# A change to a kernel

A Trainium2 kernel in raw Bass. Each change is traced through the code before it is run; then its result is given, and at the end why.

## The inputs

From the reference program:

~~~python
D_MODEL = 2048
BATCH = 1
SEQ = 256
DEPTH = 1
CHUNK = 64
MIX_WIDTH = D_MODEL
ATT_WIDTH = MIX_WIDTH // 2
HG_WIDTH = MIX_WIDTH - ATT_WIDTH
ATT_HEAD_DIM = 128
ATT_HEADS = ATT_WIDTH // ATT_HEAD_DIM
ATT_LEFT_CHUNKS = 8
ATT_BAND = ATT_LEFT_CHUNKS + 1
MAX_REL = 128
HG_EXPAND = 128
HG_HEADS = HG_WIDTH // HG_EXPAND
HG_KDIM = HG_EXPAND
HG_FDIM = HG_HEADS * HG_KDIM
HG_VDIM = HG_WIDTH // HG_HEADS
IN_SPLITS = (ATT_WIDTH, ATT_WIDTH, ATT_WIDTH, ATT_WIDTH, HG_FDIM, HG_FDIM, HG_WIDTH, HG_WIDTH)
IN_COLS = sum(IN_SPLITS)
EPS = 1e-6
MEM_LEN = 256
D_MIX = D_MODEL
POOL_WIDTH = D_MIX // 4
POOL_WINDOWS = (2, 4, 8, 16)
POOL_GROUPS = len(POOL_WINDOWS)
POOL_GROUP_DIM = POOL_WIDTH // POOL_GROUPS
MLA_V_DIM = 128
MLA_HEADS = (D_MIX // 2) // MLA_V_DIM
MLA_NOPE_DIM = 128
MLA_ROPE_DIM = 64
MLA_QK_DIM = MLA_NOPE_DIM + MLA_ROPE_DIM
Q_LORA_RANK = 512
KV_LORA_RANK = 256
X_HEADS = 4
X_WIDTH = D_MIX // 4
X_HEAD_DIM = X_WIDTH // X_HEADS
D_FF = 5632
CONV_WIDTH = 3
def setup_inputs(seed=0):
    out = dict(first_inputs(seed))
    for name, value in second_inputs(seed + 1).items():
        if name != "x":
            out[name + "_2"] = value
    return out
def setup_inputs(seed=0):
    import zlib
    import numpy as np
    out = dict(_drawn_inputs(seed))
    spreads = {}
    factors = {'b_ada': 5.239,
     'q_norm_g': 8.0,
     'k_norm_g': 8.0,
     'lower_bounds': 2.669,
     'g_mix_2': 6.189,
     'g_q_lat_2': 8.0,
     'g_kv_lat_2': 8.0,
     'g_q_mla_2': 8.0,
     'g_k_mla_2': 8.0,
     'g_mem_2': 8.0,
     'g_q_x_2': 8.0,
     'g_k_x_2': 8.0,
     'g_ffn_2': 4.256,
     'conv_b_2': 27.995}
    for name, (base, spread) in spreads.items():
        noise = np.random.default_rng([zlib.crc32(name.encode()), seed]).standard_normal(out[name].shape)
        drawn = base * np.exp(spread * noise) if base else spread * noise
        out[name] = __import__('jax').numpy.asarray(drawn.astype(out[name].dtype))
    for name, factor in factors.items():
        out[name] = (out[name] * factor).astype(out[name].dtype)
    return out
~~~

## The kernel

This version passes the check below. Parts that the changes do not touch are left out, as marked.

~~~python
from collections import deque
from contextlib import ExitStack
import concourse.bass as bass
import numpy as np
from concourse import mybir
F32 = mybir.dt.float32
F32R = mybir.dt.float32r
U8 = mybir.dt.uint8
ALU = mybir.AluOpType
ACT = mybir.ActivationFunctionType
AX = mybir.AxisListType
P = 128
T = 256
D = 2048
KT = D // P
FF = 5632
FT = FF // P
EPS = 1e-6
NEG = -1e30
HEADS = 8
RAW = 4
HALF = 1024
WS = 4
CST = {}
VEC = {}
def _layout(table, sizes):
    at = 0
    for name, n in sizes:
        table[name] = (at, at + n)
        at += n
    return at
NCST = _layout(CST, [("ident", 128), ("rot", 128), ("causal", 128), ("cos", 256), ("sin", 256),
                     ("reset", 256), ("count", 64)])
NVEC = _layout(VEC, [("norm_g", 16), ("b_ada", 48), ("g_mix", 16), ("g_ffn", 16), ("g_mem", 16),
# ... lines 35 to 37 left out
LEVELS = [0, 1, 2, 4, 8, 16, 32, 64]
def plan():
    def s_tile(w, cols, kts=KT):
        return [(w, kt, cols) for kt in range(kts)]
    out = []
    def stat(w, c):
        out.append(("s", w, s_tile(w, (c,))))
    def mov(w, c):
        for q in range(4):
            out.append(("m", w, [(w, 4 * q + k, (c + 128 * j,)) for k in range(4) for j in range(4)]))
    def ada(part, kt):
        out.append(("a", (part, kt), None))
# ... lines 50 to 94 left out
        both = [(qu, k, (192 * h,)) for h in hs for k in range(4)]
        halves += [both[:8], both[8:]]
        halves.append([(qu, k, (384 * j + 128, 384 * j + 320)) for j in (2 * g, 2 * g + 1) for k in range(4)])
    def tile_halves(c):
        t = s_tile("w_in_2", (c,))
        return [t[:8], t[8:]]
# ... lines 101 to 119 left out
    def __init__(self, sems):
        self.sems = sems
        self.count = dict.fromkeys(sems, 0)
        self.queue = {e: [] for e in ("pe", "act", "dve", "pool", "sp")}
        self.seen = {e: {} for e in self.queue}
# ... lines 125 to 137 left out
    def op(self, eng, fn, after, mark=True):
        w = self.waits(eng, after)
        got = None
        if mark:
            self.count[eng] += 1
            got = (eng, self.count[eng])
        self.queue[eng].append((w, fn, self.sems[eng] if mark else None, 1))
        return got
    def dma(self, sem, fn, after, eng="sp"):
        w = self.waits(eng, after)
        self.count[sem] += 16
        self.queue[eng].append((w, fn, self.sems[sem], 16))
        return (sem, self.count[sem])
    def now(self):
        return [(e, self.count[e]) for e in ("pe", "act", "dve", "pool") if self.count[e]]
    def emit(self, name, eng):
        for w, fn, sem, by in self.queue[name]:
            for s, v in w:
                eng.wait_ge(self.sems[s], v)
            ins = fn(eng)
            if sem is not None:
                ins.then_inc(sem, by)
class Slots:
    def __init__(self, aps, busy=None):
        self.aps = aps
        self.busy = [list(busy or []) for _ in aps]
        self.at = 0
    def take(self):
        i = self.at
        self.at = (i + 1) % len(self.aps)
        return i, self.aps[i], self.busy[i]
    def done(self, i, *toks):
        self.busy[i] = list(toks)
def program(nc, wts, ada, xT, memT, cb, cst, vec, msk, wpool, dt, out):
    with ExitStack() as ctx:
        at = [nc.sbuf_base + (-nc.sbuf_base) % 32]
        slab = ctx.enter_context(nc.sbuf_tensor("slab", [P, (nc.sbuf_top - at[0]) // 4 - 8], F32))
        def sb(name, shape, dtype=F32, size=4):
            t = nc.alloc_sbuf_tensor_at(name, shape, dtype, offset=at[0])
            at[0] += int(np.prod(shape[1:])) * size
            at[0] += (-at[0]) % 32
            return t
# ... lines 180 to 189 left out
        cols = sb("cols", [P, 160])
        early = nc.alloc_sbuf_tensor_at("early", [P, 4096], F32, offset=at[0])
        hB = sb("hB", [P, KT, 512], F32R)
        NW = (nc.sbuf_top - 64 - at[0]) // 4
        NW = min(NW, 13700)
        work = sb("work", [P, NW])
        ps = [ctx.enter_context(nc.psum_tensor(f"ps{i}", [P, 512], F32)) for i in range(8)]
        names = ["pe", "act", "dve", "pool", "const", "xin", "min", "cin", "dtin", "out"] + [f"raw{i}" for i in range(RAW)]
        F = Flow({n: ctx.enter_context(nc.semaphore(f"s_{n}")) for n in names})
        def c_(name):
            a, b = CST[name]
            return cs[:, a:b]
        def v_(name, i=0):
            a, _ = VEC[name]
            return vs[:, a + i:a + i + 1]
        def act(o, i, f, *after, **kw):
            return F.op("act", lambda e: e.activation(o, i, f, **kw), after)
        def tt(o, a, b, op, *after, eng="dve"):
            return F.op(eng, lambda e: e.tensor_tensor(o, a, b, op), after)
        def ts(o, a, s1, s2, op0, op1, *after, eng="dve"):
            if op1 is None:
                return F.op(eng, lambda e: e.tensor_scalar(o, a, s1, None, op0), after)
            return F.op(eng, lambda e: e.tensor_scalar(o, a, s1, s2, op0, op1), after)
        def stt(o, a, s, b, op0, op1, *after):
            return F.op("dve", lambda e: e.scalar_tensor_tensor(out=o, in0=a, scalar=s, in1=b, op0=op0, op1=op1), after)
        def recip(o, a, *after):
            return F.op("dve", lambda e: e.reciprocal(o, a), after)
        def copy(o, a, *after):
            return F.op("dve", lambda e: e.tensor_copy(o, a), after)
        def mm(o, l, r, start, stop, *after, mark=False):
            return F.op("pe", lambda e: e.matmul(o, l, r, start=start, stop=stop), after, mark)
        def tr(o, i, *after, mark=False):
            return F.op("pe", lambda e: e.transpose(o, i, c_("ident")), after, mark)
        bank_free = [[] for _ in range(8)]
        k_const = None
        for dst, src in ((cs, cst), (vs, vec), (wp, wpool)):
            k_const = F.dma("const", (lambda d, s: lambda e: e.dma_start(d[:], s))(dst, src), [])
        k_ones = F.op("dve", lambda e: e.memset(ones[:], 1.0), [])
        def carve(at, *shape, of=None):
            n = int(np.prod(shape))
            assert at + n <= (NW if of is None else 4096), (at, n)
            ap = (work if of is None else of)[:, at:at + n]
            if len(shape) == 2:
                ap = ap.rearrange("p (a b) -> p a b", a=shape[0])
            if len(shape) == 3:
                ap = ap.rearrange("p (a b c) -> p a b c", a=shape[0], b=shape[1])
            return ap, at + n
        NE = 3
# ... lines 238 to 241 left out
        kx, at0 = carve(at0, 4, T)
        vx, at0 = carve(at0, 2, 512)
        base = at0
        k = F.dma("const", lambda e: e.dma_start(kx, msk.rearrange("p (a b) -> p a b", b=T)), [])
        k_const = k
        k_mask = copy(mk[:].rearrange("p a b -> p (a b)"), kx.rearrange("p a b -> p (a b)"), k)
        def rstd(dst, t1, t2, ss, n, *after):
            k = act(t1, ss, ACT.Copy, *after, scale=1.0 / n, bias=EPS)
            k_sum = k
            k = act(t2, t1, ACT.Ln, k)
            k = act(dst, t2, ACT.Exp, k, scale=-0.5)
            k1 = tt(t2, dst, dst, ALU.mult, k)
            k1 = stt(t2, t2, -0.5, t1, ALU.mult, ALU.mult, k1)
            k1 = stt(dst, t2, 1.5, dst, ALU.add, ALU.mult, k1)
            return k1, k_sum
        def split(hl, kt, src, *after):
            hi = hl[:, kt, 0:T]
            a = act(hi, src, ACT.Copy, *after)
            return tt(hl[:, kt, T:2 * T], src, hi.bitcast(F32), ALU.subtract, a, *after)
        entries = plan()
        w_at = {}
# ... lines 263 to 265 left out
        def issue(j, *after):
            kind = entries[j][0]
            src = ada[w_at[j]] if kind == "a" else wts[w_at[j]]
            r = j % RAW
            raw_dma[j] = F.dma(f"raw{r}", lambda e: e.dma_start(raw[:, r, :], src), after)
# ... lines 271 to 300 left out
        def step():
            for _ in range(2):
                turn[0] ^= 1
                lane = lanes[turn[0]]
                if lane:
                    try:
                        next(lane[0])
                    except StopIteration:
                        lane.popleft()
                    return
        def drain():
            while lanes[0] or lanes[1]:
                step()
        gb = [0]
        def gemm_bank():
            b = gb[0]
            gb[0] = (b + 1) % 4
            return b
# ... lines 319 to 334 left out
        def s_unit(blocks, hl, htok):
            s_half(blocks[:8], hl, htok)
            return s_half(blocks[8:], hl, htok)
        def s_tile(hl, htok, then, order=range(KT)):
            b = gemm_bank()
            order = list(order)
            return s_unit([(b, kt, i == 0, i == KT - 1, (lambda k: then(b, k))) for i, kt in enumerate(order)], hl, htok)
# ... lines 342 to 361 left out
        def m_unit(parts, hl, htok):
            m_half(parts[:2], hl, htok)
            return m_half(parts[2:], hl, htok)
        def m_group(hl, htok, then):
            bs = [gemm_bank(), gemm_bank()]
            for q in range(4):
                k = m_unit([(bs, 4 * q + j, q + j == 0, q == 3 and j == 3, (lambda k: then(bs, k))) for j in range(4)], hl, htok)
            return k
        def evac(b, dst, k, busy, r=None, r_tok=None):
            i, lo, was = ev.take()
            a = act(lo, ps[b][:, T:2 * T], ACT.Copy, k, was)
            v = tt(dst, ps[b][:, 0:T], lo, ALU.add, a, k, busy)
            ev.done(i, v)
            bank_free[b] = [v]
            if r is not None:
                v = tt(dst, dst, r, ALU.mult, v, r_tok)
            return v
        def sigm(e, src, scale, *after):
            k = act(e, src, ACT.Exp, *after, scale=scale)
            k = ts(e, e, 1.0, None, ALU.add, None, k)
            return recip(e, e, k)
        def head(banks, pairs, adds, vals, causal, B, then, *after):
            blocks = [(0, 0), (1, 0), (1, 1)] if causal else [(0, 0), (0, 1), (1, 0), (1, 1)]
            n0 = 1 if causal else 2
            S, X = ps[banks[0]], ps[banks[1]]
# ... lines 387 to 410 left out
            pt = B["pt"]
            k = act(pt[:, 0:n * P], X[:, 0:n * P], ACT.Copy, k, B["free"])
            bank_free[banks[1]] = [k]
            yield
            v, v_tok = vals
            k1 = mm(S[:, 0:T], v[0], pt[:, 0:T], True, False, k, v_tok, bank_free[banks[0]])
            if causal:
                k1 = mm(S[:, P:T], v[1], pt[:, T:T + P], False, True, mark=True)
            else:
                k1 = mm(S[:, 0:T], v[1], pt[:, T:2 * T], False, True, mark=True)
            used = then(S[:, 0:T], k1)
            bank_free[banks[0]] = used
            B["free"] = used + [k1]
        def head_norm(bank, src, dst, gcol, n, B, scale, *after):
            a = act(B["sq"], src, ACT.Square, *after, B["sqfree"])
            yield
            k = mm(ps[bank][:, 0:T], ones[:], B["sq"], True, True, a, k_ones, bank_free[bank], mark=True)
            r, free = rstd(B["r"], B["t1"], B["t2"], ps[bank][:, 0:T], n, k, B["sqfree"])
            bank_free[bank] = [free]
            if scale != 1.0:
                r = ts(B["r"], B["r"], scale, None, ALU.mult, None, r)
            v = stt(dst, src, gcol, B["r"], ALU.mult, ALU.mult, r, *after)
            B["sqfree"] = [v]
            B["tok"] = v
        memf, a1 = carve(base, KT, T)
        tA, a1 = carve(a1, 6, T)
        cbt, a1 = carve(a1, D)
        cb_at = a1 - D
        ce, a1 = carve(a1, D)
        k_x = F.dma("xin", lambda e: e.dma_start(xs[:], xT), [], "act")
        k_c = F.dma("cin", lambda e: e.dma_start(cbt, cb), [], "act")
        k_m = F.dma("min", lambda e: e.dma_start(memf, memT), [], "act")
        for j in range(RAW):
            issue(j)
        k = sigm(ce, cbt, -1.0, k_c)
        k_cb = tt(cbt, cbt, ce, ALU.mult, k)
        sqs = Slots([tA[:, 0, :], tA[:, 1, :]])
        def sumsq(bank, src, toks, n):
            for kt in range(n):
                i, sq, was = sqs.take()
                a = act(sq, src[:, kt, :], ACT.Square, toks, was)
                k = mm(ps[bank][:, 0:T], ones[:], sq, kt == 0, kt == n - 1, a, k_ones, bank_free[bank] if kt == 0 else None, mark=True)
                sqs.done(i, k)
            return k
        k = sumsq(4, memf, [k_m], KT)
        r_tok, free = rstd(tA[:, 2, :], tA[:, 3, :], ev.aps[0], ps[4][:, 0:T], D, k)
        bank_free[4] = [free]
        htB = [None] * KT
        for kt in range(KT):
            v = stt(memf[:, kt, :], memf[:, kt, :], v_("g_mem", kt), tA[:, 2, :], ALU.mult, ALU.mult, r_tok, k_m, k_const)
            htB[kt] = split(hB, kt, memf[:, kt, :], v)
        k = sumsq(5, xs, [k_x], KT)
        r_tok, free = rstd(tA[:, 2, :], tA[:, 3, :], ev.aps[0], ps[5][:, 0:T], D, k, htB[KT - 1])
        bank_free[5] = [free]
        rx = tA[:, 2, :]
        rx_tok = r_tok
        ev.busy[0] = [r_tok]
        hf = Slots([tA[:, 4, :], tA[:, 5, :]])
        mod = cols[:, 0:48]
        htA = [None] * KT
        gate_tok = [None] * KT
        def take_ada(which, src, k):
            part, kt = which
            o = mod[:, part * 16 + kt:part * 16 + kt + 1]
            k = F.op("dve", lambda e: e.tensor_tensor_reduce(src, src, cbt, 1.0, 0.0, ALU.mult, ALU.add, o), [k, k_cb])
            k1 = ts(o, o, v_("b_ada", part * 16 + kt), 1.0 if part == 1 else 0.0, ALU.add, ALU.add, k, k_const)
            if part == 2:
                gate_tok[kt] = k1
            if part == 1:
                scale_tok[kt] = ts(o, o, v_("norm_g", kt), None, ALU.mult, None, k1)
            if part == 0:
                i, y, was = hf.take()
# ... lines 483 to 488 left out
        BK = {"sq": tA[:, 0, :], "r": tA[:, 1, :], "t1": tA[:, 3, :], "t2": rm, "sqfree": [rx_tok], "tok": None}
        kx_tok = [None] * 4
        vx_tok = []
        def mem_k(j):
            def then(b, k):
                v = evac(b, kx[:, j, :], k, k_mask)
                def task():
                    yield from head_norm(6, kx[:, j, :], kx[:, j, :], v_("g_k_x"), P, BK, 1.0, v)
                    kx_tok[j] = BK["tok"]
                lanes[0].append(task())
            return then
        for j in range(4):
            s_tile(hB, htB, mem_k(j))
        def mem_v(bs, k):
            for t in range(2):
                a = act(vx[:, t, :], ps[bs[t]][:, :], ACT.Copy, k)
                bank_free[bs[t]] = [a]
                vx_tok.append(a)
# ... lines 507 to 509 left out
        lbc = cols[:, 48:56]
        oml = cols[:, 56:64]
# ... lines 512 to 517 left out
        k1 = tt(oml, l1, t8, ALU.subtract, k)
        k0 = act(lbc, lbc, ACT.Exp, k0)
        k1 = act(oml, oml, ACT.Exp, k1)
# ... lines 521 to 523 left out
        k_lb = ts(oml, lbc, -1.0, 1.0, ALU.mult, ALU.add, k)
        fence = F.now()
        a1 = 0
        fin_ap, a1 = carve(a1, 2, 512, of=early)
        qin_ap, a1 = carve(a1, 2, 512, of=early)
        zin_ap, a1 = carve(a1, 2, 512, of=early)
        kk_, a1 = carve(a1, 512, of=early)
        E_ap, a1 = carve(a1, 512, of=early)
        a1 = base
        bt, a1 = carve(a1, HEADS, T)
        vin_ap, a1 = carve(a1, 2, 2, 512)
        free_lo = a1
        M_ap, a1 = carve(a1, 2, 512)
        assert a1 <= cb_at, (a1, cb_at)
        a1 = cb_at + D
        free_hi = a1
        AT_ap, a1 = carve(a1, 2, 384)
        dl, a1 = carve(a1, 8)
        so, a1 = carve(a1, 3, T)
        k_dt = F.dma("dtin", lambda e: e.dma_start(bt, dt), [fence], "pool")
        hs = {"free": list(fence), "sqfree": list(fence)}
        fin = Slots([fin_ap[:, i, :] for i in range(2)], fence)
        qin = Slots([qin_ap[:, i, :] for i in range(2)], fence)
        zin = Slots([zin_ap[:, i, :] for i in range(2)], fence)
        vin = Slots([vin_ap[:, i] for i in range(2)], fence)
        htC = [None] * KT
        RB = {"sq": so[:, 0, :], "r": so[:, 1, :], "t1": so[:, 0, :], "t2": so[:, 2, :]}
        def v4(ap, h):
            return ap.rearrange("p (n b w) -> p n b w", b=2, w=h)
        def recurrence(pr, fi, qi, zi, v, v_tok, toks, last_of_v):
            f, q, z = fin.aps[fi], qin.aps[qi], zin.aps[zi]
            ftok, qtok = toks["f"], toks["q"]
            free = hs["free"]
            a = sigm(kk_, f, 1.0, ftok, free)
            c = sigm(E_ap, f, -1.0, ftok, free)
            ktok, btok = [], []
            for j in range(2):
                h = 2 * pr + j
                w = slice(j * T, (j + 1) * T)
                ktok.append(ts(kk_[:, w], kk_[:, w], oml[:, h:h + 1], None, ALU.mult, None, a, k_lb))
                g = ts(E_ap[:, w], E_ap[:, w], oml[:, h:h + 1], lbc[:, h:h + 1], ALU.mult, ALU.add, c, k_lb)
                g = act(E_ap[:, w], E_ap[:, w], ACT.Ln, g)
                btok.append(F.op("dve", (lambda o, d: lambda e: e.tensor_tensor_scan(o, c_("reset"), d, 0.0, ALU.mult, ALU.add))(
                    f[:, w], E_ap[:, w]), [g, a, c]))
            b = f
            c = sigm(M_ap[:, 0, :], q, -1.0, qtok, free)
            qtok = tt(q, q, M_ap[:, 0, :], ALU.mult, c)
            ready = btok + ktok + [qtok]
            zero = F.op("dve", lambda e: e.memset(AT_ap, 0.0), [free])
            mfree = [[qtok], list(free)]
            efree = btok
            mt = None
            sel = [zero]
            yield
            def prep(level, m, mf, ef):
                M = M_ap[:, m, :]
                if level == 64:
                    last = b.rearrange("p (n w) -> p n w", w=64)
                    lst = last[:, :, 63:64].broadcast_to([P, 8, 64])
                    k = tt(E_ap.rearrange("p (n w) -> p n w", w=64), lst, last, ALU.subtract, ready, ef)
                    k = act(E_ap, E_ap, ACT.Exp, k)
                    d = act(dl, last[:, :, 63], ACT.Exp, ready, ef)
                    e1 = tt(kk_, kk_, E_ap, ALU.mult, k, mf, ef)
                    k = act(E_ap, b, ACT.Exp, e1)
                    e2 = tt(q, q, E_ap, ALU.mult, k)
                    k1 = copy(v4(M, 64)[:, :, 0, :], v4(kk_, 64)[:, :, 0, :], e1, mf)
                    k2 = copy(v4(M, 64)[:, :, 1, :], v4(q, 64)[:, :, 1, :], e2, mf)
                    return [k1, k2], [e2], d, [e1, e2]
# ... lines 592 to 600 left out
            tiles = [(j, t) for j in range(2) for t in range(2)]
            def pick(li, bank, k):
                src = ps[bank][:, :].rearrange("p (j t w) -> p j t w", j=2, t=2)
                m = mk[:, li, :]
                o = []
                for j in range(2):
                    for t in range(2):
                        dst = AT_ap[:, j, 2 * t * P:2 * t * P + P]
                        o.append(F.op("dve", (lambda d, s: lambda e: e.copy_predicated(d, m, s))(dst, src[:, j, t, :]),
                                      [k, sel, k_mask]))
                bank_free[bank] = o
                return o
# ... lines 613 to 620 left out
            for li in range(1, 8):
# ... lines 622 to 631 left out
                else:
                    nxt = 1 - mcur
                    M = M_ap[:, nxt, :]
                    mt = []
                    for j in range(2):
# ... lines 637 to 640 left out
                        mt.append(ts(M[:, o + 192:o + 256], q[:, o + 192:o + 256], dl[:, 4 * j + 2:4 * j + 3], None, ALU.mult, None, both, d, mfree[nxt]))
                sel = pick(li, bank, k)
                mcur = nxt
            yield
            for j in range(2):
                k = mm(ps[4][:, j * P:(j + 1) * P], M_ap[:, mcur, j * T:j * T + P], M_ap[:, mcur, j * T + P:j * T + T], True, True,
                       mt, bank_free[4], mark=j == 1)
            a = act(AT_ap[:, :, P:2 * P], ps[4][:, 0:T].rearrange("p (j w) -> p j w", j=2), ACT.Copy, k, zero)
            bank_free[4] = [a]
            at_ready = sel + [a]
            kM = k
            yield
            bank = 5
            for j in range(2):
                o = ps[bank][:, j * T:(j + 1) * T]
                h = (2 * pr + j) % 4
                mm(o, v[:, 0, h * P:(h + 1) * P], AT_ap[:, j, 0:T], True, False, at_ready, v_tok, bank_free[bank])
                k = mm(o[:, P:T], v[:, 1, h * P:(h + 1) * P], AT_ap[:, j, T:T + P], False, True, mark=True)
            kPV = k
            zt = toks["z"]
            c = sigm(E_ap, z, -1.0, zt, both)
            zt = tt(z, z, E_ap, ALU.mult, c)
            fr = []
            for j in range(2):
                o = ps[bank][:, j * T:(j + 1) * T]
                a = act(RB["sq"], o, ACT.Square, kPV, hs["sqfree"])
                yield
                k = mm(ps[4][:, 0:T], ones[:], RB["sq"], True, True, a, bank_free[4], mark=True)
                r, f0 = rstd(RB["r"], RB["t1"], RB["t2"], ps[4][:, 0:T], P, k, hs["sqfree"])
                bank_free[4] = [f0]
                g = stt(RB["r"], o, v_("hg_norm_g"), RB["r"], ALU.mult, ALU.mult, r, kPV)
                g2 = tt(RB["r"], RB["r"], z[:, j * T:(j + 1) * T], ALU.mult, g, zt)
                htC[8 + 2 * pr + j] = split(hB, 8 + 2 * pr + j, RB["r"], g2, k_memdone)
                hs["sqfree"] = [htC[8 + 2 * pr + j]]
                fr.append(g)
            bank_free[bank] = fr
            end = hs["sqfree"] + [kM, kPV, zt]
            fin.done(fi, *end)
            qin.done(qi, *end)
# ... lines 680 to 682 left out
            hs["free"] = end
        def val_then(dst, busy, toks):
            def then(bs, k):
                for t in range(2):
                    a = act(dst[:, t, :], ps[bs[t]][:, :], ACT.Copy, k, busy)
                    bank_free[bs[t]] = [a]
                    toks.append(a)
            return then
# ... lines 691 to 707 left out
        for s in range(2):
            B = {}
# ... lines 710 to 727 left out
        def chunk_head(h, s, toks, v, v_tok):
            B = sets[s]
# ... lines 730 to 739 left out
            def then(po, k):
                g = tt(o, po, B["z"], ALU.mult, k, zt)
                htC[h] = split(hB, h, o, g, k_memdone)
                return [g, htC[h]]
# ... lines 744 to 752 left out
        for pr in range(4):
# ... lines 754 to 758 left out
            for s in range(2):
                h = 2 * pr + s
                B = sets[s]
# ... lines 762 to 765 left out
                for key in ("q", "k", "z"):
                    def then(b, k, key=key, B=B, busy=busy, toks=toks):
                        toks[key] = evac(b, B[key], k, busy)
                    k_hA = s_tile(hA, htA, then)
# ... lines 770 to 772 left out
        fence = F.now()
        a1 = base
        rm2, a1 = carve(a1, T)
        rm3, a1 = carve(a1, T)
        sq2, a1 = carve(a1, 2, T)
        yv_ap, a1 = carve(a1, 2, T)
# ... lines 779 to 781 left out
        xtok = [k_x] * KT
        mid = {"rm": list(fence)}
        def residual(hl, ht, gcol, hfree, scale, first_bank, n=KT):
            def make(j):
                def then(b, k):
                    i, y, was = yv.take()
                    v = evac(b, y, k, was)
                    if scale is None:
                        v2 = tt(xs[:, j, :], xs[:, j, :], y, ALU.add, v, xtok[j])
                    else:
                        v2 = stt(xs[:, j, :], y, scale[:, j:j + 1], xs[:, j, :], ALU.mult, ALU.add, v, xtok[j], gate_tok[j])
                    i2, sq, was2 = sqs.take()
                    a = act(sq, xs[:, j, :], ACT.Square, v2, was2)
                    g = ts(y, xs[:, j, :], v_(gcol, j), None, ALU.mult, None, v2, k_const)
                    ht[j] = split(hl, j, y, g, hfree)
                    yv.done(i, ht[j])
                    xtok[j] = v2
                    def task():
                        q = mm(ps[first_bank][:, 0:T], ones[:], sq, j == 0, j == n - 1, a, bank_free[first_bank] if j == 0 else None, mark=True)
                        sqs.done(i2, q)
                        mid["sum"] = q
                        if j == n - 1:
                            r, f0 = rstd(rm, rm2, rm3, ps[first_bank][:, 0:T], D, q, mid["rm"])
                            bank_free[first_bank] = [f0]
                            mid["r"] = r
                        return
                        yield
                    lanes[0].append(task())
                return then
            return make
        ht2 = [None] * KT
        make = residual(hA, ht2, "g_mix", [k_hA], mod[:, 32:48], 4)
        late = list(range(8, 16)) + list(range(8))
        for j in range(KT):
            k_hB = s_tile(hB, htC, make(j), late)
        drain()
        fence = F.now()
        a1 = mixbase
        zz, a1 = carve(a1, 6, T)
        zq, zkv = zz[:, 0:4, :], zz[:, 4:6, :]
        qr_ = zz[:, 0:2, :]
        E1, a1 = carve(a1, 2, T)
        krr, a1 = carve(a1, T)
        krp, a1 = carve(a1, T)
        kn, a1 = carve(a1, 4, T)
        vv, a1 = carve(a1, 2, 512)
        qn_, a1 = carve(a1, 4, T)
        sets = []
        for s in range(2):
            B = {}
# ... lines 832 to 838 left out
        pz, a1 = carve(a1, 16 + T)
        pd, a1 = carve(a1, 16 + T)
        extra = [[zz[:, 2, :], zz[:, 3, :], zz[:, 4, :]], [zz[:, 5, :], E1[:, 0, :], E1[:, 1, :]]]
        lat_tok = {}
        def lat(name, j, dst):
            def then(b, k):
                lat_tok[(name, j)] = evac(b, dst, k, fence, rm, mid["r"])
            return then
# ... lines 847 to 851 left out
        def latent_norm(src, toks, n, gname, at, bank):
            for j in range(n):
                i, sq, was = sqs.take()
                a = act(sq, src[:, j, :], ACT.Square, toks[j], was)
                k = mm(ps[bank][:, 0:T], ones[:], sq, j == 0, j == n - 1, a, bank_free[bank] if j == 0 else None, mark=True)
                sqs.done(i, k)
            B = sets[bank % 2]
            r0 = B["p"][:, 0:T]
            r1 = B["p"][:, T:512]
            r2 = B["pt"][:, 0:T]
            r, f0 = rstd(r0, r1, r2, ps[bank][:, 0:T], n * P, k, B["free"])
            bank_free[bank] = [f0]
            for j in range(n):
                g = stt(src[:, j, :], src[:, j, :], v_(gname, j), r0, ALU.mult, ALU.mult, r, toks[j])
                htL[at + j] = split(hB, at + j, src[:, j, :], g, k_hB)
            B["free"] = [htL[at + n - 1]]
            return
            yield
        lanes[0].append(latent_norm(zq, [lat_tok[("q", j)] for j in range(4)], 4, "g_q_lat", 8, 4))
        lanes[0].append(latent_norm(zkv, [lat_tok[("kv", j)] for j in range(2)], 2, "g_kv_lat", 0, 5))
        kr_tok = {}
        def kr_then(b, k):
            v = evac(b, krr, k, fence, rm, mid["r"])
            def task():
                g = ts(krp, krr, v_("gk_rope"), None, ALU.mult, None, v, fence)
                s = act(krr, krr, ACT.Square, g)
                kr_tok["sq"] = s
                k1 = mm(ps[6][:, 0:T], c_("rot"), krp, True, True, g, bank_free[6], k_const, mark=True)
                B = sets[1]
                t = B["pt"][:, 0:T]
                u = tt(t, ps[6][:, 0:T], c_("sin"), ALU.mult, k1, B["free"])
                w = tt(krp, krp, c_("cos"), ALU.mult, k1)
                kr_tok["rope"] = tt(krp, krp, t, ALU.add, u, w)
                bank_free[6] = [u]
                B["free"] = [kr_tok["rope"]]
                return
                yield
# ... lines 889 to 897 left out
        def many(at, kts, thens):
            blocks = []
            for then in thens:
                b = gemm_bank()
                for i in range(kts):
                    blocks.append((b, at + i, i == 0, i == kts - 1, (lambda b, then: lambda k: then(b, k))(b, then)))
            return s_half(blocks, hB, htL)
        def keep(dst, toks, i):
            def then(b, k):
                toks[i] = evac(b, dst, k, batch["free"])
            return then
# ... lines 909 to 912 left out
            def vals(bs, k):
                vv_tok.clear()
                for t in range(2):
                    a = act(vv[:, t, :], ps[bs[t]][:, :], ACT.Copy, k, batch["free"])
                    bank_free[bs[t]] = [a]
                    vv_tok.append(a)
# ... lines 919 to 924 left out
        def latent_head(h, s):
            B = sets[s]
            E = extra[s]
            banks = (4 + 2 * s, 5 + 2 * s)
            b0, b1 = banks
            half = slice(64 * (h % 2), 64 * (h % 2) + 64)
            j = h // 2
            sq, r, t1 = E
            vt = list(vv_tok)
            t2 = B["p"][:, 0:T]
            sqr = B["p"][:, T:512]
            free = B["free"] + lat_free
            a = act(sq, qn_[:, h % 4, :], ACT.Square, qn_tok[h], free)
            c = act(sqr[half, :], qr_[half, j % 2, :], ACT.Square, qr_tok[j], free)
            g = ts(qr_[half, j % 2, :], qr_[half, j % 2, :], vs[half, VEC["gq_rope"][0]:VEC["gq_rope"][0] + 1], None, ALU.mult, None, c, qr_tok[j])
            yield
            mm(ps[b0][:, 0:T], ones[:], sq, True, False, a, bank_free[b0])
            k = mm(ps[b0][:, 0:T], ones[half, :], sqr[half, :], False, True, c, mark=True)
            k1 = mm(ps[b1][:, 0:T], cs[half, CST["rot"][0]:CST["rot"][1]], qr_[half, j % 2, :], True, True, g, bank_free[b1], mark=True)
            rt, f0 = rstd(r, t1, t2, ps[b0][:, 0:T], 192, k, free)
            bank_free[b0] = [f0]
            rt = ts(r, r, 192 ** -0.5, None, ALU.mult, None, rt)
            qt = stt(qn_[:, h % 4, :], qn_[:, h % 4, :], v_("gq_nope"), r, ALU.mult, ALU.mult, rt, a)
            t = B["pt"][:, 0:T]
            u = tt(t[half, :], ps[b1][half, 0:T], cs[half, CST["sin"][0]:CST["sin"][1]], ALU.mult, k1, free)
            bank_free[b1] = [u]
            w = tt(qr_[half, j % 2, :], qr_[half, j % 2, :], cs[half, CST["cos"][0]:CST["cos"][1]], ALU.mult, k1)
            w = tt(qr_[half, j % 2, :], qr_[half, j % 2, :], t[half, :], ALU.add, u, w)
            w = tt(qr_[half, j % 2, :], qr_[half, j % 2, :], r[half, :], ALU.mult, w, rt)
            a = act(sq, kn[:, h % 4, :], ACT.Square, kn_tok[h], k)
            yield
            mm(ps[b0][:, 0:T], ones[:], sq, True, False, a, bank_free[b0])
            k = mm(ps[b0][:, 0:T], ones[half, :], krr[half, :], False, True, kr_tok["sq"], mark=True)
            rt, f0 = rstd(r, t1, t2, ps[b0][:, 0:T], 192, k, w, qt)
            bank_free[b0] = [f0]
            kt_ = stt(kn[:, h % 4, :], kn[:, h % 4, :], v_("gk_nope"), r, ALU.mult, ALU.mult, rt, a)
            kr = t1
            w2 = tt(kr[half, :], krp[half, :], r[half, :], ALU.mult, rt, kr_tok["rope"])
            yield
            o = sq
            def then(po, k):
                g = copy(o, po, k, kt_)
                htD[4 + h] = split(hB, 4 + h, o, g, kl["tok"])
                return [g, htD[4 + h]]
            vals = ([vv[:, t, (h % 4) * P:(h % 4 + 1) * P] for t in range(2)], vt)
            B["free"] = [kt_, w2, w, u]
            yield from head(banks, [(qn_[:, h % 4, :], kn[:, h % 4, :]), (qr_[half, j % 2, :], kr[half, :])],
                            lambda a, b: [c_("causal")] if a == b else [], vals, True, B, then, qt, w, kt_, w2, k_const)
        def cross_head(h, s, src, tok):
            B = sets[s]
            E = extra[s]
            X = {"sq": E[0], "r": E[1], "t1": E[2], "t2": B["p"][:, 0:T], "sqfree": B["free"] + lat_free, "tok": None}
# ... lines 977 to 981 left out
            def then(po, k):
                g = copy(o, po, k, qt)
                htD[12 + h] = split(hB, 12 + h, o, g, k_hB)
                return [g, htD[12 + h]]
# ... lines 986 to 989 left out
        def wait_lane(s):
            while lanes[s]:
                step()
# ... lines 993 to 998 left out
            def then(b, k, j=j):
                s = j % 2
                if j >= 2:
                    wait_lane(s)
                tok = evac(b, sets[s]["mq"], k, sets[s]["mqfree"], rm, mid["r"])
                lanes[s].append(cross_head(j, s, sets[s]["mq"], tok))
# ... lines 1005 to 1029 left out
                def task():
                    b2 = gemm_bank()
                    q = mm(ps[b2][:, 0:T], wp[:, g, :], keep_z, True, True, c, bank_free[b2], mark=True)
                    o = ts(keep_z, ps[b2][:, 0:T], v_("pool_scale", g), None, ALU.mult, None, q)
                    bank_free[b2] = [o]
                    htD[g] = split(hB, g, keep_z, o, kl["tok"])
                    yv.done(i, htD[g])
                    return
                    yield
# ... lines 1039 to 1049 left out
        want(done_half[0])
        fence = F.now()
        mid["rm"] = list(fence)
        ht3 = [None] * KT
        make = residual(hA, ht3, "g_ffn", [k_hA], None, 5)
        for j in range(KT):
            k_hB = s_tile(hB, htD, make(j))
        drain()
        fence = F.now()
        hid, a1 = carve(low, FT, T)
        gp = []
        for i in range(2):
            g, a1 = carve(a1, T + 2)
            gp.append(g)
        ge, a1 = carve(a1, T)
        zs = [F.op("dve", (lambda g: lambda e: e.memset(g[:, 0:2], 0.0))(g), [fence]) for g in gp]
        gs = Slots(gp, [fence, zs])
        hid_tok = [None] * FT
        htF = [None] * (2 * FT)
        ring_busy = [[k_hB] for _ in range(KT)]
        gef = {"free": list(fence)}
        def split_hid(n):
            htF[n] = split(hB, n % KT, hid[:, n % FT, :], hid_tok[n % FT], ring_busy[n % KT])
        def gate_then(j):
            def then(b, k):
                i, g, was = gs.take()
                v = evac(b, g[:, 2:T + 2], k, [was, fence], rm, mid["r"])
                hj = hid[:, j, :]
                k1 = ts(hj, g[:, 2:T + 2], v_("conv_w", 88 + j), v_("conv_b", j), ALU.mult, ALU.add, v, fence)
                k1 = stt(hj, g[:, 1:T + 1], v_("conv_w", 44 + j), hj, ALU.mult, ALU.add, k1)
                k1 = stt(hj, g[:, 0:T], v_("conv_w", j), hj, ALU.mult, ALU.add, k1)
                gs.done(i, k1)
                c = sigm(ge, hj, -1.0, k1, gef["free"])
                c = tt(hj, hj, ge, ALU.mult, c)
                gef["free"] = [c]
                hid_tok[j] = tt(hj, hj, rm, ALU.mult, c, mid["r"])
            return then
        def up_then(j):
            def then(b, k):
                i, lo, was = ev.take()
                a = act(lo, ps[b][:, T:2 * T], ACT.Copy, k, was)
                v = tt(lo, ps[b][:, 0:T], lo, ALU.add, a)
                bank_free[b] = [v]
                hid_tok[j] = tt(hid[:, j, :], hid[:, j, :], lo, ALU.mult, v, hid_tok[j])
                ev.done(i, hid_tok[j])
                if j < KT:
                    split_hid(j)
            return then
# ... lines 1098 to 1111 left out
                        def then(k, b=b, j=8 * part + b):
                            i, lo, was = ev.take()
                            a = act(lo, ps[b][:, T:2 * T], ACT.Copy, k, was)
                            v = tt(lo, ps[b][:, 0:T], lo, ALU.add, a)
                            bank_free[b] = [v]
                            v = tt(xs[:, j, :], xs[:, j, :], lo, ALU.add, v, xtok[j])
                            ev.done(i, v)
                            F.dma("out", lambda e: e.dma_start(out[j * P:(j + 1) * P, :], xs[:, j, :]), [v])
# ... lines 1120 to 1124 left out
        def _(e):
            F.emit("sp", e)
            e.wait_ge(F.sems["out"], F.count["out"])
        @block.scalar
        def _(e):
            F.emit("act", e)
        @block.vector
        def _(e):
            F.emit("dve", e)
        @block.gpsimd
        def _(e):
            F.emit("pool", e)
        @block.tensor
        def _(e):
            F.emit("pe", e)
# ... lines 1140 to 1143 left out
    def put(name, a):
        c[:, CST[name][0]:CST[name][1]] = a
# ... lines 1146 to 1166 left out
def kernel(**inputs):
# ... lines 1168 to 1182 left out
        for j, (wn, kt, cols) in enumerate(blocks):
# ... lines 1184 to 1187 left out
    def tiles(a):
        return np.ascontiguousarray(a.T.reshape(KT, P, T).transpose(1, 0, 2))
    vec = np.zeros((P, NVEC), np.float32)
    def put(name, *arrays):
        a, b = VEC[name]
        vec[:, a:b] = np.concatenate([np.ravel(v) for v in arrays]).reshape(b - a, P).T
# ... lines 1194 to 1212 left out
    args = [nc.dram_tensor(f"in_{n}", a.shape, mybir.dt.from_np(a.dtype), kind="ExternalInput").ap() for n, a in arrays.items()]
    args.append(nc.dram_tensor("out_T", (D, T), F32, kind="ExternalOutput").ap())
# ... lines 1215 to 1218 left out
~~~

## The check

Each version is built for the chip and then run in the instruction-level simulator with its race detector on. The run must end, and the outputs must be finite and agree with the reference within bounds. A version can fail by a data race, a semaphore race, a deadlock, NaN or inf, wrong values, a read of memory that it has not written, or a refusal by the build. The simulator fills memory that was never written with NaN and refuses most reads of bytes that still belong to an earlier tile.

## Change 1, to the kernel above

~~~diff
--- before.py
+++ after.py
@@ -245,15 +245,17 @@
         k = F.dma("const", lambda e: e.dma_start(kx, msk.rearrange("p (a b) -> p a b", b=T)), [])
         k_const = k
         k_mask = copy(mk[:].rearrange("p a b -> p (a b)"), kx.rearrange("p a b -> p (a b)"), k)
+        def tables(name):
+            F.op("act", lambda e: e.preload_act_table_set(name), [], False)
+        k_eps = F.op("dve", lambda e: e.memset(cols[:, 159:160], EPS), [])
         def rstd(dst, t1, t2, ss, n, *after):
-            k = act(t1, ss, ACT.Copy, *after, scale=1.0 / n, bias=EPS)
-            k_sum = k
-            k = act(t2, t1, ACT.Ln, k)
-            k = act(dst, t2, ACT.Exp, k, scale=-0.5)
+            a = act(t2, ss, ACT.Ln, *after, k_eps, scale=1.0 / n, bias=cols[:, 159:160])
+            d = ts(t1, ss, 1.0 / n, EPS, ALU.mult, ALU.add, *after)
+            k = act(dst, t2, ACT.Exp, a, scale=-0.5)
             k1 = tt(t2, dst, dst, ALU.mult, k)
-            k1 = stt(t2, t2, -0.5, t1, ALU.mult, ALU.mult, k1)
+            k1 = stt(t2, t2, -0.5, t1, ALU.mult, ALU.mult, k1, d)
             k1 = stt(dst, t2, 1.5, dst, ALU.add, ALU.mult, k1)
-            return k1, k_sum
+            return k1, [a, d]
         def split(hl, kt, src, *after):
             hi = hl[:, kt, 0:T]
             a = act(hi, src, ACT.Copy, *after)
@@ -426,7 +428,7 @@
             yield
             k = mm(ps[bank][:, 0:T], ones[:], B["sq"], True, True, a, k_ones, bank_free[bank], mark=True)
             r, free = rstd(B["r"], B["t1"], B["t2"], ps[bank][:, 0:T], n, k, B["sqfree"])
-            bank_free[bank] = [free]
+            bank_free[bank] = free
             if scale != 1.0:
                 r = ts(B["r"], B["r"], scale, None, ALU.mult, None, r)
             v = stt(dst, src, gcol, B["r"], ALU.mult, ALU.mult, r, *after)
@@ -442,8 +444,8 @@
         k_m = F.dma("min", lambda e: e.dma_start(memf, memT), [], "act")
         for j in range(RAW):
             issue(j)
-        k = sigm(ce, cbt, -1.0, k_c)
-        k_cb = tt(cbt, cbt, ce, ALU.mult, k)
+        k_cb = act(cbt, cbt, ACT.Silu, k_c)
+        tables("natural_log_exp_and_others")
         sqs = Slots([tA[:, 0, :], tA[:, 1, :]])
         def sumsq(bank, src, toks, n):
             for kt in range(n):
@@ -454,14 +456,14 @@
             return k
         k = sumsq(4, memf, [k_m], KT)
         r_tok, free = rstd(tA[:, 2, :], tA[:, 3, :], ev.aps[0], ps[4][:, 0:T], D, k)
-        bank_free[4] = [free]
+        bank_free[4] = free
         htB = [None] * KT
         for kt in range(KT):
             v = stt(memf[:, kt, :], memf[:, kt, :], v_("g_mem", kt), tA[:, 2, :], ALU.mult, ALU.mult, r_tok, k_m, k_const)
             htB[kt] = split(hB, kt, memf[:, kt, :], v)
         k = sumsq(5, xs, [k_x], KT)
         r_tok, free = rstd(tA[:, 2, :], tA[:, 3, :], ev.aps[0], ps[5][:, 0:T], D, k, htB[KT - 1])
-        bank_free[5] = [free]
+        bank_free[5] = free
         rx = tA[:, 2, :]
         rx_tok = r_tok
         ev.busy[0] = [r_tok]
@@ -554,23 +556,26 @@
             f, q, z = fin.aps[fi], qin.aps[qi], zin.aps[zi]
             ftok, qtok = toks["f"], toks["q"]
             free = hs["free"]
-            a = sigm(kk_, f, 1.0, ftok, free)
-            c = sigm(E_ap, f, -1.0, ftok, free)
-            ktok, btok = [], []
+            a = act(kk_, f, ACT.Sigmoid, ftok, free, scale=-1.0)
+            c = act(E_ap, f, ACT.Sigmoid, ftok, free)
+            sq_ = act(M_ap[:, 0, :], q, ACT.Sigmoid, qtok, free)
+            sz_ = act(M_ap[:, 1, :], z, ACT.Sigmoid, toks["z"], free)
+            ktok, g = [], []
             for j in range(2):
                 h = 2 * pr + j
                 w = slice(j * T, (j + 1) * T)
+                g.append(ts(E_ap[:, w], E_ap[:, w], oml[:, h:h + 1], lbc[:, h:h + 1], ALU.mult, ALU.add, c, k_lb))
                 ktok.append(ts(kk_[:, w], kk_[:, w], oml[:, h:h + 1], None, ALU.mult, None, a, k_lb))
-                g = ts(E_ap[:, w], E_ap[:, w], oml[:, h:h + 1], lbc[:, h:h + 1], ALU.mult, ALU.add, c, k_lb)
-                g = act(E_ap[:, w], E_ap[:, w], ACT.Ln, g)
-                btok.append(F.op("dve", (lambda o, d: lambda e: e.tensor_tensor_scan(o, c_("reset"), d, 0.0, ALU.mult, ALU.add))(
-                    f[:, w], E_ap[:, w]), [g, a, c]))
+            g = act(E_ap, E_ap, ACT.Ln, g)
+            tables("natural_log_exp_and_others")
+            btok = [F.op("dve", (lambda o, d: lambda e: e.tensor_tensor_scan(o, c_("reset"), d, 0.0, ALU.mult, ALU.add))(
+                f[:, w], E_ap[:, w]), [g, a, c]) for w in (slice(0, T), slice(T, 2 * T))]
             b = f
-            c = sigm(M_ap[:, 0, :], q, -1.0, qtok, free)
-            qtok = tt(q, q, M_ap[:, 0, :], ALU.mult, c)
+            qtok = tt(q, q, M_ap[:, 0, :], ALU.mult, sq_)
+            zt = tt(z, z, M_ap[:, 1, :], ALU.mult, sz_)
             ready = btok + ktok + [qtok]
             zero = F.op("dve", lambda e: e.memset(AT_ap, 0.0), [free])
-            mfree = [[qtok], list(free)]
+            mfree = [[qtok], [zt]]
             efree = btok
             mt = None
             sel = [zero]
@@ -657,9 +662,6 @@
                 mm(o, v[:, 0, h * P:(h + 1) * P], AT_ap[:, j, 0:T], True, False, at_ready, v_tok, bank_free[bank])
                 k = mm(o[:, P:T], v[:, 1, h * P:(h + 1) * P], AT_ap[:, j, T:T + P], False, True, mark=True)
             kPV = k
-            zt = toks["z"]
-            c = sigm(E_ap, z, -1.0, zt, both)
-            zt = tt(z, z, E_ap, ALU.mult, c)
             fr = []
             for j in range(2):
                 o = ps[bank][:, j * T:(j + 1) * T]
@@ -667,7 +669,7 @@
                 yield
                 k = mm(ps[4][:, 0:T], ones[:], RB["sq"], True, True, a, bank_free[4], mark=True)
                 r, f0 = rstd(RB["r"], RB["t1"], RB["t2"], ps[4][:, 0:T], P, k, hs["sqfree"])
-                bank_free[4] = [f0]
+                bank_free[4] = f0
                 g = stt(RB["r"], o, v_("hg_norm_g"), RB["r"], ALU.mult, ALU.mult, r, kPV)
                 g2 = tt(RB["r"], RB["r"], z[:, j * T:(j + 1) * T], ALU.mult, g, zt)
                 htC[8 + 2 * pr + j] = split(hB, 8 + 2 * pr + j, RB["r"], g2, k_memdone)
@@ -797,15 +799,14 @@
                     yv.done(i, ht[j])
                     xtok[j] = v2
                     def task():
+                        yield
                         q = mm(ps[first_bank][:, 0:T], ones[:], sq, j == 0, j == n - 1, a, bank_free[first_bank] if j == 0 else None, mark=True)
                         sqs.done(i2, q)
                         mid["sum"] = q
                         if j == n - 1:
                             r, f0 = rstd(rm, rm2, rm3, ps[first_bank][:, 0:T], D, q, mid["rm"])
-                            bank_free[first_bank] = [f0]
+                            bank_free[first_bank] = f0
                             mid["r"] = r
-                        return
-                        yield
                     lanes[0].append(task())
                 return then
             return make
@@ -860,7 +861,7 @@
             r1 = B["p"][:, T:512]
             r2 = B["pt"][:, 0:T]
             r, f0 = rstd(r0, r1, r2, ps[bank][:, 0:T], n * P, k, B["free"])
-            bank_free[bank] = [f0]
+            bank_free[bank] = f0
             for j in range(n):
                 g = stt(src[:, j, :], src[:, j, :], v_(gname, j), r0, ALU.mult, ALU.mult, r, toks[j])
                 htL[at + j] = split(hB, at + j, src[:, j, :], g, k_hB)
@@ -942,7 +943,7 @@
             k = mm(ps[b0][:, 0:T], ones[half, :], sqr[half, :], False, True, c, mark=True)
             k1 = mm(ps[b1][:, 0:T], cs[half, CST["rot"][0]:CST["rot"][1]], qr_[half, j % 2, :], True, True, g, bank_free[b1], mark=True)
             rt, f0 = rstd(r, t1, t2, ps[b0][:, 0:T], 192, k, free)
-            bank_free[b0] = [f0]
+            bank_free[b0] = f0
             rt = ts(r, r, 192 ** -0.5, None, ALU.mult, None, rt)
             qt = stt(qn_[:, h % 4, :], qn_[:, h % 4, :], v_("gq_nope"), r, ALU.mult, ALU.mult, rt, a)
             t = B["pt"][:, 0:T]
@@ -956,7 +957,7 @@
             mm(ps[b0][:, 0:T], ones[:], sq, True, False, a, bank_free[b0])
             k = mm(ps[b0][:, 0:T], ones[half, :], krr[half, :], False, True, kr_tok["sq"], mark=True)
             rt, f0 = rstd(r, t1, t2, ps[b0][:, 0:T], 192, k, w, qt)
-            bank_free[b0] = [f0]
+            bank_free[b0] = f0
             kt_ = stt(kn[:, h % 4, :], kn[:, h % 4, :], v_("gk_nope"), r, ALU.mult, ALU.mult, rt, a)
             kr = t1
             w2 = tt(kr[half, :], krp[half, :], r[half, :], ALU.mult, rt, kr_tok["rope"])
@@ -1061,13 +1062,11 @@
         for i in range(2):
             g, a1 = carve(a1, T + 2)
             gp.append(g)
-        ge, a1 = carve(a1, T)
         zs = [F.op("dve", (lambda g: lambda e: e.memset(g[:, 0:2], 0.0))(g), [fence]) for g in gp]
         gs = Slots(gp, [fence, zs])
         hid_tok = [None] * FT
         htF = [None] * (2 * FT)
         ring_busy = [[k_hB] for _ in range(KT)]
-        gef = {"free": list(fence)}
         def split_hid(n):
             htF[n] = split(hB, n % KT, hid[:, n % FT, :], hid_tok[n % FT], ring_busy[n % KT])
         def gate_then(j):
@@ -1079,9 +1078,7 @@
                 k1 = stt(hj, g[:, 1:T + 1], v_("conv_w", 44 + j), hj, ALU.mult, ALU.add, k1)
                 k1 = stt(hj, g[:, 0:T], v_("conv_w", j), hj, ALU.mult, ALU.add, k1)
                 gs.done(i, k1)
-                c = sigm(ge, hj, -1.0, k1, gef["free"])
-                c = tt(hj, hj, ge, ALU.mult, c)
-                gef["free"] = [c]
+                c = act(hj, hj, ACT.Silu, k1)
                 hid_tok[j] = tt(hj, hj, rm, ALU.mult, c, mid["r"])
             return then
         def up_then(j):
~~~

### Trace

1. Hunks in order.
- `tables`, `k_eps`, `rstd`: new memset of `cols[:, 159:160]`; Ln reads `ss` (PSUM) with a pointer bias into `t2`; a new VectorE `ts` reads the same `ss` into `t1`; the second return value is `[a, d]`.
- `head_norm`: `bank_free[bank] = free`.
- `k_cb`: Silu in place on `cbt`, then a table preload; `ce` is unused.
- `bank_free[4] = free`, `bank_free[5] = free` in the prologue.
- `recurrence` start: four Sigmoids into `kk_`, `E_ap`, `M_ap[:, 0, :]`, `M_ap[:, 1, :]`; one Ln over all of `E_ap`; `zt` moved early; `mfree = [[qtok], [zt]]`.
- `recurrence` end: the late `sigm(E_ap, z, ...)` removed; `bank_free[4] = f0`.
- `residual.task`: `yield` moved to the top, so the matmul and `sqs.done(i2, q)` come one `step()` later.
- `latent_norm`, `latent_head`: `bank_free[...] = f0`.
- FFN gate: `ge` and `gef` removed; Silu in place on `hj`.

2. New `rstd`, who reads `ss`? Before, one ScalarE Copy read `ss` and everything else read SBUF. Now:
`a = act(t2, ss, ACT.Ln, *after, k_eps, scale=1.0 / n, bias=cols[:, 159:160])`
`d = ts(t1, ss, 1.0 / n, EPS, ALU.mult, ALU.add, *after)`
`act` queues on "act", `ts` on "dve". `d` waits on `*after` only, not on `a`; `a` does not wait on `d`. `F.op` passes only the `after` list to `self.waits`, whose body is left out.

3. First call by hand: `k = sumsq(4, memf, [k_m], KT)`, then `rstd(tA[:, 2, :], tA[:, 3, :], ev.aps[0], ps[4][:, 0:T], D, k)`. `k` is the mark of matmul kt = 15 on `s_pe`. The ScalarE queue holds Silu, the preload, 16 Squares, then Ln waiting on `k` and on the DVE token `k_eps`. The VectorE queue holds the `ones` memset, the `k_mask` copy, the `k_eps` memset, then `d` waiting on `k` alone. Is there an indirect order? ScalarE's DVE wait is on `k_eps`, which comes before `d`. VectorE's first wait on a ScalarE token after `d` is `tt(t2, dst, dst, ALU.mult, k)`, issued behind `d`. Both reads of `ps[4][:, 0:T]`, 128 partitions by 1 KiB of one bank, are released by the same semaphore value with nothing between them.

4. Does read beside read matter? The Trainium skill, page "PSUM — Partial Sum Buffer", states that two different engines on one bank and quadrant at once raise a collision error, a ScalarE read against a VectorE read included, and that the colliding readers mostly get wrong data. Compare `evac`, where `tt(dst, ps[b][:, 0:T], lo, ALU.add, a, k, busy)` waits on the ScalarE read `a` of the same bank. The new `rstd` has no such token. This is an unordered pair on a PSUM bank, present from the first call and on every later one, among them bank 5 (`xs`), bank 6 (`head_norm`), bank 4 in `recurrence`, banks 4 to 7 in `latent_head`.

5. `t1` aliasing: `RB` has `"sq": so[:, 0, :]` and `"t1": so[:, 0, :]`. `d` writes `t1` after `k`, the matmul that read `sq`, so the overwrite is ordered. The next Square into `RB["sq"]` waits on `hs["sqfree"]`, the split token downstream of the last `stt`. `stt(t2, t2, -0.5, t1, ..., k1, d)` carries `d`. `tt(t2, dst, dst, ...)` waits on Exp, which read `t2`. In `latent_head`, `w2` writes `kr = t1` after `rt`, the final `stt`. These hold.

6. `bank_free[...] = [a, d]`: a flat list of two tokens, the same shape as `[v]` in `evac`. The next matmul into the bank waits on both readers, so the write side is covered at every call.

7. The bias operand `cols[:, 159:160]` is a float32 `[128, 1]` SBUF column inside `cols` of width 160, written by the `k_eps` memset, which `a` waits on. Printed users of `cols` take 0:48, 48:56 and 56:64; `l1` and `t8` are defined in lines left out. Value: ln(ss/n + eps), the same argument as before, and `t1` is ss/n + eps again.

8. Sigmoid signs: `sigm(e, src, scale)` gives 1/(1+exp(scale·src)). Old `kk_` used scale 1.0, that is sigmoid(−f); new `Sigmoid` with `scale=-1.0` agrees. Old `E_ap`, q, z and `ce` used −1.0, that is sigmoid(+x), matching the plain Sigmoid and Silu.

9. `recurrence` order. `M_ap[:, 1, :]` is written by `sz_` after `free = hs["free"]`, which is the previous `end` holding `kM`, the last printed matmul reading `M_ap`. It is read by `zt`, and the next writer waits on `mfree[1] = [zt]`. Ln over `E_ap` waits on both `g` tokens; both scans wait on `[g, a, c]`, covering the reads of `f` before it is overwritten. The removed block waited on `both` before writing `E_ap`; that write is gone with it, and the next trip's write waits on `end`, downstream of `prep`. `zt` is still defined for `g2` and `end`. The early use of `toks["z"]` needs the key at the first step; the caller is left out.

10. Table sets. The Trainium skill, page "ScalarE: Activation LUTs", says the compiler back end places a load before each activation that needs one. `tables` passes `mark=False`, so no count moves. On `preload_act_table_set` the Trainium skill does not say, so no finding rests on it.

11. Deferred `residual.task`. `sqs` has two slots: j = 0 takes slot 0, j = 1 slot 1, j = 2 slot 0 again with `was2 = busy[0]`. Task 0 now needs two `step()` calls before `sqs.done(0, q)` runs, and a task that yields once is popped on its second call. If fewer than two calls per tile reach lane 0, the Square of j = 2 is queued without waiting on the matmul of j = 0, and overwrites `sq`. The `step()` calls sit in `s_half`, which is left out, as is this phase's `sqs`. The place stays open, and comes far later than step 3. `drain()` runs every task before `mid["r"]` is used.

12. FFN gate: `act(hj, hj, ACT.Silu, k1)` waits on the last convolution `stt`; the following `tt` waits on `c`. `ge` was private scratch, so dropping `gef` removes no needed wait, and space shrinks by 1 KiB per partition.

13. Weighing. The unordered ScalarE and VectorE reads of `ps[4][:, 0:T]` in the first `rstd` follow from printed lines alone, hold on every schedule, and are met in the prologue. Behind it rank the possible `sq` slot reuse of step 11, also a data race, and a refusal of the preload call, which the printed lines cannot decide. The forecast is a data race in the form of a PSUM bank conflict on bank 4.

Verdict before the run: it fails with a data race (chance of passing: 14 in 100).

### Result

The version failed with a data race.

~~~text
PsumBankConflict: PSUM bank conflict (core 0): Activation READ(ps4) and the earlier DVE READ(ps4) both use PSUM bank 4, partitions 0-31, and nothing orders them: the earlier instruction is DVE instruction #4 and engine Activation is only synchronized with DVE instructions through #3.
Prior Instruction I-3628 : DVE TensorScalarPtr wait:S[s_pe]>=16 out=[dt.float32@work_62_set+7936:[[13700, 128], [1, 256]]] in=[dt.float32@ps4_set:[[512, 128], [1, 256]], 0.00048828125, 0.000001] op0=AluOpType.mult reverse0=False op1=AluOpType.add reverse1=False apply_transpose=False is_tensor_scalar_addr=False is_scalar_tensor_tensor=False is_tensor_tensor_scan=False negate_second_output=False  update:S[s_dve]++1
Current Instruction I-1000 : ACT Activation wait:S[s_pe]>=16 out=[dt.float32@work_62_set:[[13700, 128], [1, 256]]] in=[dt.float32@ps4_set:[[512, 128], [1, 256]], dt.float32@cols_59_set+159:[[160, 128], [1, 1]], 0.00048828125, 0] func=ActivationFunctionType.Ln  update:S[s_act]++1
~~~

## Trying a fix

Step 3 found it. DVE #4, I-3628, is `d`; Activation I-1000 is Ln `a`. Both wait for `s_pe` at 16 and read `ps4`; Activation knows DVE only through #3, the `k_eps` memset. A repair can order the reads inside `rstd`, which covers every call.

~~~diff
--- before.py
+++ after.py
@@ -251,5 +251,5 @@
         def rstd(dst, t1, t2, ss, n, *after):
             a = act(t2, ss, ACT.Ln, *after, k_eps, scale=1.0 / n, bias=cols[:, 159:160])
-            d = ts(t1, ss, 1.0 / n, EPS, ALU.mult, ALU.add, *after)
+            d = ts(t1, ss, 1.0 / n, EPS, ALU.mult, ALU.add, *after, a)
             k = act(dst, t2, ACT.Exp, a, scale=-0.5)
             k1 = tt(t2, dst, dst, ALU.mult, k)
~~~

With `a` in its wait list, `d` starts only after Ln has read the bank. `a` needs nothing issued after it, so no cycle arises, and no count or space total moves. `[a, d]` still guards the next matmul. The abort may have hidden a later fault: slot reuse in `sqs` through the deferred `task`, a missing `toks["z"]`, or an overlap with `cols[:, 159:160]`. These rest on left-out lines, so passing is likely but not certain. Chance of passing: 72 in 100.

The patched version passed the check.

The run confirms that ordering the two reads clears the fault; the `sqs`, `toks["z"]` and `cols` risks, guesses at left-out lines, did not show (the patched version was not run on a chip). The patch cures the fault at every call of `rstd`. It gives up only the overlap of `d` with the Ln; `d` may still run beside the Exp, which reads SBUF. No other place needs mending for it in the printed lines.

## Why change 1 failed

The rule comes from the Trainium skill, page "PSUM — Partial Sum Buffer": two engines may not access one bank and quadrant at once, even when both only read. Before the change, one ScalarE Copy was the only reader of `ss`. A chip would likely be harmed too (not run): one semaphore value releases both reads, and that page reports a collision error and mostly wrong data for such an overlap.

The trace in hindsight. Steps 2 to 4 decided it.

Step 4 is false in "banks 4 to 7 in `latent_head`": `rstd` there reads only `ps[b0]`, with `b0 = 4 + 2 * s`, so banks 4 and 6. Step 3 leaves out the three `dma_start` calls that the ScalarE queue also holds (`k_x`, `k_c`, `k_m`); they wait on nothing, so they do not order the two reads. Step 11 is too broad in "fewer than two calls per tile". Suppose lane 0 is empty at the start and each tile makes one `step()` call on it before its `then`; the lines that would show this are left out. The calls in tiles 1 and 2 then finish task 0 before `then` of j = 2, and the first Square left without its wait would be that of j = 3.

Step 2 rested on the left-out `waits`, so "printed lines alone" in step 13 says too much; the message shows that `waits` adds no order between the two reads. Steps 7, 9 and 11 also touched left-out lines. The patched version keeps the bias column of step 7, the early `toks["z"]` of step 9, the preload of step 10 and the deferred `residual` task of step 11, so none of them fails the check; on a chip they are not run.

To carry over. When a change splits one read of a PSUM result into parallel ScalarE and VectorE reads, check that one read is ordered after the other, unless the two can only touch different banks or quadrants. A shared wait on the producing matmul does not order two readers of the same bank and quadrant.
